# Two-layer hybrid network: S5 and short convolution, conformer convolution, gated FFNs

A Trainium2 kernel in Tile, and a series of changes to it. Each change is traced through the code, then its result is given.

The 1072 tokens are handled as two halves of 536 columns, and every dense product is three TensorE matmuls over high and low `F32R` parts made by `weight`, by `split` and, for the GLU input, by the loop that fills `yal`. The first layer mixes four S5 tiles (`u_tile`, `s5_const`, `s5_main`) with four short-convolution tiles (`z_tile`); the second mixes through `pw1`, the 31-tap `conv31` and `pw2`, and each layer ends in an `FFN` of 11 groups whose `down` adds into `xres`. Half-width tensors live in `NSLOT` buffers of one tag in pool `sl`, wider ones in four `big` buffers, weights in `wp`, small constants and states in `sm`, and matmul outputs in eight PSUM banks. `conv31` is a generator: `Filler` advances it at each `tick()`, so its instructions are written between those of a single-half FFN run, and `drain` issues what is left. Tile derives all semaphores from the accesses and gives each tile a slot at its first write.

## The inputs

The reference program's inputs, by name, type and shape:

~~~text
x_prompt: float32 [1, 1024, 1024]
x_sample: float32 [8, 4, 1024]
state_ssm_re: float32 [1, 8, 32, 64]
state_ssm_im: float32 [1, 8, 32, 64]
state_sconv: float32 [1, 8, 2, 512]
state_cconv: float32 [1, 8, 30, 1024]
state_ffn: float32 [2, 8, 2, 2816]
meta_tokens: float32 [16, 1024]
norm_mix: float32 [2, 1024]
norm_ffn: float32 [2, 1024]
norm_final: float32 [1024]
w_in_even: float32 [1, 1024, 2048]
ssm_lam_re: float32 [1, 32, 64]
ssm_lam_im: float32 [1, 32, 64]
ssm_log_dt: float32 [1, 32]
ssm_b_re: float32 [1, 32, 64, 16]
ssm_b_im: float32 [1, 32, 64, 16]
ssm_c_re: float32 [1, 32, 16, 64]
ssm_c_im: float32 [1, 32, 16, 64]
ssm_d: float32 [1, 512]
w_glu: float32 [1, 512, 512]
b_glu: float32 [1, 512]
w_sconv: float32 [1, 3, 512]
w_out_even: float32 [1, 1024, 1024]
w_conf_pw1: float32 [1, 1024, 2048]
b_conf_pw1: float32 [1, 2048]
w_conf_dw: float32 [1, 31, 1024]
conf_ln_g: float32 [1, 1024]
conf_ln_b: float32 [1, 1024]
w_conf_pw2: float32 [1, 1024, 1024]
b_conf_pw2: float32 [1, 1024]
w_ffn_up: float32 [2, 1024, 5632]
w_ffn_conv: float32 [2, 3, 2816]
w_ffn_down: float32 [2, 2816, 1024]
~~~

## The kernel

This version passes the check below.

~~~python
import math
from contextlib import ExitStack
import numpy as np
import concourse.bacc as bacc
import concourse.bass as bass
import concourse.tile as tile
from concourse import mybir
from concourse.bass_utils import run_bass_kernel_spmd
from concourse.masks import make_identity
F32 = mybir.dt.float32
F32R = mybir.dt.float32r
AF = mybir.ActivationFunctionType
ALU = mybir.AluOpType
PSUM = bass.MemoryType.PSUM
DRAM = bass.MemoryType.DRAM
P = 128
D = 1024
KT = D // P
NP_ = 1040
NS = 8
DS = 4
T = NP_ + NS * DS
HT = T // 2
HP1 = NP_ - HT
BLK = ((0, 272), (272, 264))
BOTH = (0, 1)
FF = 2816
FT = FF // P
Q = 8
NC = NP_ // Q
G = 32
GP = G // 2
ST = 64
SI = 16
UC = NC + 2 * NS
YC = NC + NS
APAD = 2 + NP_ + NS * 6
EPS = 1e-6
PI = math.pi
W31 = 30
MUL, ADD, SUB = ALU.mult, ALU.add, ALU.subtract
SPLIT0, SPLIT1 = 8, 8
NSLOT = 65
def build(nc, tc, ctx, a):
    sm = ctx.enter_context(tc.tile_pool(name="sm", bufs=1))
    sl = ctx.enter_context(tc.tile_pool(name="sl", bufs=1))
    wp = ctx.enter_context(tc.tile_pool(name="wp", bufs=3))
    ps = ctx.enter_context(tc.tile_pool(name="ps", bufs=8, space=PSUM))
    dr = ctx.enter_context(tc.tile_pool(name="dr", bufs=1, space=DRAM))
    V, A, PL, PE, SY = nc.vector, nc.scalar, nc.gpsimd, nc.tensor, nc.sync
    def slot(name, shape=None, dt=F32):
        shape = shape or [P, HT]
        assert math.prod(shape[1:]) <= 576
        t = sl.tile([P, 576], dt, tag="s", name=name, bufs=NSLOT)
        v = t[:shape[0], :math.prod(shape[1:])]
        if len(shape) > 2:
            n = " ".join(f"d{i}" for i in range(len(shape) - 1))
            v = v.rearrange(f"p ({n}) -> p {n}", **{f"d{i}": shape[i + 1] for i in range(len(shape) - 2)})
        return v
    def big(name, shape):
        n = math.prod(shape[1:])
        t = sl.tile([P, Q * UC], F32, tag="b", name=name, bufs=4)
        v = t[:shape[0], :n]
        if len(shape) > 2:
            n = " ".join(f"d{i}" for i in range(len(shape) - 1))
            v = v.rearrange(f"p ({n}) -> p {n}", **{f"d{i}": shape[i + 1] for i in range(len(shape) - 2)})
        return v
    def small(name, shape):
        return sm.tile(shape, F32, tag=name, name=name)
    def bank(name):
        return ps.tile([P, 512], F32, tag="ps", name=name)
    def load(name, shape):
        t = small(name, shape)
        SY.dma_start(t, a[name])
        return t
    def tt(o, x, y, op, e=V):
        e.tensor_tensor(o, x, y, op=op)
    def bc_(ap, n, shape):
        return ap.unsqueeze(n).to_broadcast(shape)
    state = dict(n=0, cyc=(V, PL))
    def weight(name, idx):
        raw = wp.tile([P, 1024], F32, tag="raw", name="raw", bufs=2)
        SY.dma_start(raw, a[name][idx])
        h = wp.tile([P, 1024], F32R, tag="wh", name="wh", bufs=3)
        l = wp.tile([P, 1024], F32R, tag="wl", name="wl", bufs=3)
        A.activation(h, raw, AF.Copy)
        e = state["cyc"][state["n"] % len(state["cyc"])]
        state["n"] += 1
        tt(l, raw, h.bitcast(F32), SUB, e)
        return h, l
    def dense(pairs, halves=BOTH):
        banks = {(hf, b): bank("mm") for hf in halves for b in range(2)}
        n = len(pairs)
        for k, (wh, wl, x) in enumerate(pairs):
            for i in range(3):
                for hf in halves:
                    xx = x[hf][1 if i == 1 else 0]
                    for b, (t0, n_) in enumerate(BLK):
                        PE.matmul(banks[hf, b][:, :n_], wl if i == 2 else wh, xx[:, t0:t0 + n_],
                                  start=(k == 0 and i == 0), stop=(k == n - 1 and i == 2))
        return banks
    def wslice(w, k):
        return w[0][:, k * P:(k + 1) * P], w[1][:, k * P:(k + 1) * P]
    def full_k(w, xs, halves=BOTH):
        return dense([wslice(w, k) + (xs[k],) for k in range(KT)], halves)
    def split(src, name, scale=None, eng=V):
        h = slot(name + "h", dt=F32R)
        l = slot(name + "l", dt=F32R)
        if scale is None:
            A.activation(h, src, AF.Copy)
            tt(l, src, h.bitcast(F32), SUB, eng)
        else:
            A.activation(h, src, AF.Copy, scale=scale)
            V.scalar_tensor_tensor(l, src, scale, h.bitcast(F32), op0=MUL, op1=SUB)
        return h, l
    def evac(dst, banks, hf, rs):
        for b, (t0, n) in enumerate(BLK):
            tt(dst[:, t0:t0 + n], banks[hf, b][:, :n], rs[hf][:, t0:t0 + n], MUL)
    ident = small("ident", [P, P])
    make_identity(nc, ident)
    ones = small("ones", [P, P])
    PL.memset(ones, 1.0 / D)
    eps = small("eps", [P, 1])
    PL.memset(eps, EPS)
    hpi = small("hpi", [P, 1])
    PL.memset(hpi, PI / 2)
    gam = load("gam", [P, 5, KT])
    class Filler:
        def __init__(self, gen, rate):
            self.gen, self.rate, self.due = gen, rate, 0.0
            state["fill"] = self
        def drain(self):
            state["fill"] = None
            for _ in self.gen:
                pass
    def tick():
        f = state.get("fill")
        if f:
            f.due += f.rate
            while f.due >= 1:
                f.due -= 1
                if next(f.gen, f) is f:
                    state["fill"] = None
                    return
    class Norm:
        def __init__(self):
            self.acc = {}
        def add(self, x, hf, eng=PL):
            sq = slot("sq")
            A.activation(sq, x, AF.Square)
            if hf not in self.acc:
                self.acc[hf] = sq
            else:
                tt(self.acc[hf], self.acc[hf], sq, ADD, eng)
        def rstd(self, hf):
            r = slot("rstd")
            for t0, n in BLK:
                b = bank("nrm")
                PE.matmul(b[:, :n], ones, self.acc[hf][:, t0:t0 + n], start=True, stop=True)
                A.activation(r[:, t0:t0 + n], b[:, :n], AF.Sqrt, bias=eps)
                V.reciprocal(r[:, t0:t0 + n], r[:, t0:t0 + n])
            return r
    w0 = weight("w_in", 0)
    xs = []
    nm = Norm()
    for k in range(KT):
        x = big("x", [P, T])
        A.dma_start(x, a["x"][:, k])
        xh = [x[:, hf * HT:(hf + 1) * HT] for hf in BOTH]
        xs.append([split(xh[hf], "xn", gam[:, 0, k:k + 1]) for hf in BOTH])
        for hf in BOTH:
            nm.add(xh[hf], hf, (V, PL)[hf])
    rstd = [nm.rstd(hf) for hf in BOTH]
    pk = slot("pk", [P, 36, GP])
    npk = [0]
    def carve(n):
        npk[0] += n
        return pk[:, npk[0] - n:npk[0]]
    lpk = carve(3)
    SY.dma_start(lpk, a["lpk"])
    lre, lim, ldt = [lpk[:, i] for i in range(3)]
    bcb, bcc = slot("bcb", [P, 2, GP, SI]), slot("bcc", [P, 2, GP, SI])
    SY.dma_start(bcb, a["bc"][:, 0:2])
    SY.dma_start(bcc, a["bc"][:, 2:4])
    dmat = load("dmat", [32, GP])
    dmask = load("dmask", [32, SI])
    h0 = load("h0", [P, 2, GP, NS])
    dt, are, aim, mag, rho, kk, aab = [carve(1)[:, 0] for _ in range(7)]
    A.activation(dt, ldt, AF.Exp)
    tt(are, lre, dt, MUL)
    tt(aim, lim, dt, MUL)
    A.activation(mag, are, AF.Exp)
    A.activation(rho, are, AF.Exp, scale=float(Q))
    MAGIC = 12582912.0
    V.tensor_scalar(kk, aim, 1.0 / (2 * PI), MAGIC, op0=MUL, op1=ADD)
    V.tensor_scalar(kk, kk, MAGIC, None, op0=SUB)
    c1 = 6.28125
    c2 = float(np.float32(np.round((2 * PI - c1) * 2 ** 20) / 2 ** 20))
    c3 = 2 * PI - c1 - c2
    for c in (c1, c2, c3):
        V.scalar_tensor_tensor(aim, kk, -c, aim, op0=MUL, op1=ADD)
    V.tensor_scalar(aim, aim, 3.1415925, -3.1415925, op0=ALU.min, op1=ALU.max)
    V.scalar_tensor_tensor(aab, aim, -1.0, aim, op0=MUL, op1=ALU.max)
    cs = carve(2)
    A.activation(cs[:, 1], aim, AF.Sin)
    A.activation(cs[:, 0], aab, AF.Sin, bias=hpi, scale=-1.0)
    t1, t2 = carve(4), carve(4)
    pk2 = slot("pk2", [P, 36, GP])
    pw = [pk2[:, 0:9], pk2[:, 9:18]]
    npw = pk2[:, 18:27]
    e2s = slot("e2", [P, 8, 2, GP])
    V.memset(pw[0][:, 0], 1.0)
    V.memset(pw[1][:, 0], 0.0)
    tt(pw[0][:, 1], mag, cs[:, 0], MUL)
    tt(pw[1][:, 1], mag, cs[:, 1], MUL)
    for n in (1, 2, 4):
        br, bi = [bc_(pw[c][:, n], 1, [P, n, GP]) for c in range(2)]
        ar, ai = pw[0][:, 1:1 + n], pw[1][:, 1:1 + n]
        tt(t1[:, :n], ar, br, MUL)
        tt(t2[:, :n], ai, bi, MUL)
        tt(pw[0][:, 1 + n:1 + 2 * n], t1[:, :n], t2[:, :n], SUB)
        tt(t1[:, :n], ar, bi, MUL)
        tt(t2[:, :n], ai, br, MUL)
        tt(pw[1][:, 1 + n:1 + 2 * n], t1[:, :n], t2[:, :n], ADD)
    V.tensor_scalar(npw, pw[1], -1.0, None, op0=MUL)
    def csquare(o, i):
        tt(t1[:, 0:2], i, i, MUL)
        tt(t1[:, 2], t1[:, 0], t1[:, 1], SUB)
        V.scalar_tensor_tensor(t1[:, 3], i[:, 0], 2.0, i[:, 1], op0=MUL, op1=MUL)
        tt(t2[:, 0:2], t1[:, 2:4], t1[:, 2:4], MUL)
        tt(t2[:, 2], t2[:, 0], t2[:, 1], ADD)
        V.tensor_scalar(t2[:, 3], t2[:, 2], -0.5, 1.5, op0=MUL, op1=ADD)
        tt(o, t1[:, 2:4], bc_(t2[:, 3], 1, [P, 2, GP]), MUL)
    cs2, cs4 = carve(2), carve(2)
    csquare(cs2, cs)
    csquare(cs4, cs2)
    csquare(e2s[:, 0], cs4)
    for i in range(1, 8):
        csquare(e2s[:, i], e2s[:, i - 1])
    nre = carve(1)[:, 0]
    V.tensor_scalar(nre, pw[0][:, 1], 1.0, None, op0=SUB)
    nim = pw[1][:, 1]
    tt(t1[:, 0], lre, lre, MUL)
    tt(t1[:, 1], lim, lim, MUL)
    tt(t1[:, 0], t1[:, 0], t1[:, 1], ADD)
    V.reciprocal(t1[:, 0], t1[:, 0])
    ff = carve(2)
    tt(t1[:, 1], nre, lre, MUL)
    tt(t1[:, 2], nim, lim, MUL)
    tt(t1[:, 1], t1[:, 1], t1[:, 2], ADD)
    tt(ff[:, 0], t1[:, 1], t1[:, 0], MUL)
    tt(t1[:, 1], nim, lre, MUL)
    tt(t1[:, 2], nre, lim, MUL)
    tt(t1[:, 1], t1[:, 1], t1[:, 2], SUB)
    tt(ff[:, 1], t1[:, 1], t1[:, 0], MUL)
    bb, bt = slot("bb", [P, 2, GP, SI]), slot("bt", [P, 2, GP, SI])
    fr, fi = [bc_(ff[:, c], 2, [P, GP, SI]) for c in range(2)]
    tt(bt[:, 0], bcb[:, 0], fr, MUL)
    tt(bt[:, 1], bcb[:, 1], fi, MUL)
    tt(bb[:, 0], bt[:, 0], bt[:, 1], SUB)
    tt(bt[:, 0], bcb[:, 1], fr, MUL)
    tt(bt[:, 1], bcb[:, 0], fi, MUL)
    tt(bb[:, 1], bt[:, 0], bt[:, 1], ADD)
    bd = [slot("bd", [P, GP, 2 * SI]) for _ in range(2)]
    for c in range(2):
        PL.memset(bd[c], 0.0)
        for g2 in range(2):
            hp = slice(g2 * ST, (g2 + 1) * ST)
            V.tensor_copy(bd[c][hp, :, g2 * SI:(g2 + 1) * SI], bb[hp, c])
    dm = small("dm", [32, GP, SI])
    tt(dm, bc_(dmat, 2, [32, GP, SI]), bc_(dmask, 1, [32, GP, SI]), MUL)
    pst = small("pst", [P, 2, GP])
    sst = small("sst", [P, 2, GP, NS])
    def s5_const(q):
        g0 = 4 * q
        gs = slice(g0, g0 + 4)
        x1, x2 = slot("x1", [P, 4, 9, SI]), slot("x2", [P, 4, 9, SI])
        vb = [slot("vb", [P, 4, Q, SI]) for _ in range(2)]
        pr, pi = [bc_(pw[c][:, 0:8, gs].rearrange("p n g -> p g n"), 3, [P, 4, Q, SI]) for c in range(2)]
        br, bi = [bc_(bb[:, c, gs], 2, [P, 4, Q, SI]) for c in range(2)]
        y1, y2 = x1[:, :, 0:8], x2[:, :, 0:8]
        tt(y1, pr, br, MUL)
        tt(y2, pi, bi, MUL)
        tt(vb[0], y1, y2, SUB)
        tt(y1, pr, bi, MUL)
        tt(y2, pi, br, MUL)
        tt(vb[1], y1, y2, ADD)
        ws = [slot("ws", [P, 4, P]) for _ in range(2)]
        for c in range(2):
            b = bank("tr")
            for g in range(4):
                PE.transpose(b[:, g * P:(g + 1) * P], vb[c][:, g].rearrange("p r i -> p (r i)"), ident)
            A.activation(ws[c].rearrange("p g m -> p (g m)"), b, AF.Copy)
        oc = [slot("oc", [P, 4, 9, SI]) for _ in range(2)]
        pr, pi, ni = [bc_(t[:, :, gs].rearrange("p n g -> p g n"), 3, [P, 4, 9, SI]) for t in (pw[0], pw[1], npw)]
        cr, ci = [bc_(bcc[:, c, gs], 2, [P, 4, 9, SI]) for c in range(2)]
        tt(x1, pr, cr, MUL)
        tt(x2, pi, ci, MUL)
        tt(oc[0], x1, x2, SUB)
        tt(x1, pr, ci, MUL)
        tt(x2, ni, cr, MUL)
        tt(oc[1], x2, x1, SUB)
        kp = big("kp", [32, 4, 240])
        PL.memset(kp[:, :, 0:112], 0.0)
        b = bank("kt")
        for g in range(4):
            for c in range(2):
                PE.matmul(b[0:32, g * P:(g + 1) * P], bd[c][:, g0 + g],
                          oc[c][:, g, 0:8].rearrange("p n o -> p (n o)"), start=(c == 0), stop=(c == 1))
        V.tensor_copy(kp[:, :, 112:240], b[0:32].rearrange("p (g n) -> p g n", g=4))
        tt(kp[:, :, 112:128], kp[:, :, 112:128], dm[:, gs], ADD)
        tm = big("tm", [P, 8, P])
        for r in range(Q):
            for g2 in range(2):
                SY.dma_start(tm[r * SI:(r + 1) * SI, g2:8:2], kp[g2 * SI:(g2 + 1) * SI, :, SI * r:SI * r + P])
        et = [slot("et", [P, 4, NC]) for _ in range(2)]
        V.memset(et[0][:, :, 0:1], 1.0)
        V.memset(et[1][:, :, 0:1], 0.0)
        n, i = 1, 0
        x1, x2 = [t.rearrange("p a b c -> p a (b c)") for t in (x1, x2)]
        while n < NC:
            m = min(n, NC - n)
            wr, wi = [bc_(e2s[:, i, c, gs], 2, [P, 4, m]) for c in range(2)]
            er, ei = et[0][:, :, 0:m], et[1][:, :, 0:m]
            y1, y2 = x1[:, :, 0:m], x2[:, :, 0:m]
            tt(y1, er, wr, MUL)
            tt(y2, ei, wi, MUL)
            tt(et[0][:, :, n:n + m], y1, y2, SUB)
            tt(y1, er, wi, MUL)
            tt(y2, ei, wr, MUL)
            tt(et[1][:, :, n:n + m], y1, y2, ADD)
            n, i = n + m, i + 1
        return ws, oc, tm, et
    du = [dr.tile([P, Q, UC], F32, tag=f"du{q}", name=f"du{q}") for q in range(4)]
    dy = [dr.tile([P, 8, YC], F32, tag=f"dy{q}", name=f"dy{q}") for q in range(4)]
    db = [dr.tile([P, T], F32, tag=f"db{q}", name=f"db{q}") for q in range(4)]
    def cj(t, hf, b):
        t0, n = BLK[b]
        n = min(n, (HT if hf == 0 else HP1) - t0)
        return t[:, t0:t0 + n].rearrange("p (c j) -> p c j", j=Q), (hf * HT + t0) // Q, n // Q
    def sj(t, o=HP1):
        return t[:, o:o + NS * DS].rearrange("p (s j) -> p s j", j=DS)
    SB = HP1 - BLK[1][0]
    def u_tile(q, w):
        banks = full_k(w, xs)
        up = big("up", [P, Q, UC])
        PL.memset(up[:, 0:4, 0:NS], 0.0)
        PL.memset(up[:, 4:8, NS + NC:], 0.0)
        for hf in BOTH:
            for b in range(2):
                r, c0, n = cj(rstd[hf], hf, b)
                tt(up[:, :, NS + c0:NS + c0 + n].rearrange("p j c -> p c j"),
                   banks[hf, b][:, :n * Q].rearrange("p (c j) -> p c j", j=Q), r, MUL)
        s, rs = sj(banks[1, 1], SB), sj(rstd[1])
        tt(up[:, 4:8, 0:NS].rearrange("p j c -> p c j"), s, rs, MUL)
        tt(up[:, 0:4, NS + NC:].rearrange("p j c -> p c j"), s, rs, MUL)
        SY.dma_start(du[q], up)
        u = big("u", [P, 8, UC])
        for r in range(Q):
            SY.dma_start(u[r * SI:(r + 1) * SI], du[q][:, Q - 1 - r].rearrange("(g i) c -> i g c", i=SI))
        return u
    def s5_main(q, u, cst):
        ws, oc, tm, et = cst
        gs = slice(4 * q, 4 * q + 4)
        s = [slot("ss", [P, 4, YC]) for _ in range(2)]
        for c in range(2):
            for gg in range(2):
                b = bank("s")
                bv = b[:, :2 * YC].rearrange("p (g n) -> p g n", g=2)
                for g in range(2):
                    for g2 in range(2):
                        gp = 2 * gg + g
                        PE.matmul(bv[g2 * ST:(g2 + 1) * ST, g], ws[c][:, gp, g2 * ST:(g2 + 1) * ST],
                                  u[:, 2 * gp + g2, 0:YC], start=True, stop=True)
                A.activation(s[c][:, 2 * gg:2 * gg + 2], bv, AF.Copy)
        sp = [t[:, :, NS:] for t in s]
        x1 = [slot("xa", [P, 4, NC]) for _ in range(2)]
        x2 = [slot("xb", [P, 4, NC]) for _ in range(2)]
        er, ei = et
        tt(x1[0], er, sp[0], MUL)
        tt(x1[1], er, sp[1], MUL)
        tt(x2[0], ei, sp[1], MUL)
        tt(x2[1], ei, sp[0], MUL)
        tt(x1[0], x1[0], x2[0], ADD)
        tt(x1[1], x1[1], x2[1], SUB)
        hp = [slot("hp", [P, 4, YC]) for _ in range(2)]
        for c in range(2):
            for g in range(4):
                V.tensor_tensor_scan(x2[c][:, g], rho[:, 4 * q + g:4 * q + g + 1].to_broadcast([P, NC]),
                                     x1[c][:, g], 0.0, op0=MUL, op1=ADD)
        tt(x1[0], er, x2[0], MUL)
        tt(x1[1], ei, x2[1], MUL)
        tt(hp[0][:, :, 1:1 + NC], x1[0], x1[1], SUB)
        tt(x1[0], er, x2[1], MUL)
        tt(x1[1], ei, x2[0], MUL)
        tt(hp[1][:, :, 1:1 + NC], x1[0], x1[1], ADD)
        for c in range(2):
            PL.memset(hp[c][:, :, 0:1], 0.0)
            PL.tensor_copy(pst[:, c, gs].unsqueeze(2), hp[c][:, :, NC:NC + 1])
            PL.tensor_copy(hp[c][:, :, NC:], h0[:, c, gs])
        p4r, p4i = [bc_(pw[c][:, 4, gs], 2, [P, 4, NS]) for c in range(2)]
        hr, hi = h0[:, 0, gs], h0[:, 1, gs]
        y1, y2 = x1[0][:, :, 0:NS], x1[1][:, :, 0:NS]
        tt(y1, p4r, hr, MUL)
        tt(y2, p4i, hi, MUL)
        tt(y1, y1, y2, SUB)
        tt(sst[:, 0, gs], y1, s[0][:, :, 0:NS], ADD)
        tt(y1, p4r, hi, MUL)
        tt(y2, p4i, hr, MUL)
        tt(y1, y1, y2, ADD)
        tt(sst[:, 1, gs], y1, s[1][:, :, 0:NS], ADD)
        for gg in range(2):
            y = slot("y", [P, 4, YC])
            for g2 in range(2):
                hs = slice(g2 * ST, (g2 + 1) * ST)
                b = bank("y")
                bv = b[:, :2 * YC].rearrange("p (g n) -> p g n", g=2)
                for i in range(2):
                    gp = 2 * gg + i
                    PE.matmul(bv[:, i], tm[:, 2 * gp + g2], u[:, 2 * gp + g2, NS:], start=True, stop=False)
                    for c in range(2):
                        PE.matmul(bv[:, i], oc[c][hs, gp, 1:9].rearrange("p n o -> p (n o)"), hp[c][hs, gp],
                                  start=False, stop=(c == 1))
                A.activation(y[:, g2:4:2], bv, AF.Gelu_apprx_tanh)
            SY.dma_start(dy[q][:, 4 * gg:4 * gg + 4], y)
    def conv3(dst, src, w, n):
        A.activation(dst[:, :n], src[:, 0:n], AF.Copy, scale=w[:, 0:1])
        for k in (1, 2):
            V.scalar_tensor_tensor(dst[:, :n], src[:, k:k + n], w[:, k:k + 1], dst[:, :n], op0=MUL, op1=ADD)
    def s6(t, n):
        return t[:, n:n + 6 * NS].rearrange("p (s j) -> p s j", j=6)
    def last2(t, n):
        return t[:, n - 6:n + 6 * NS].rearrange("p (s j) -> p s j", j=6)[:, :, 4:6]
    scin = load("sconv_in", [P, 4, NS, 2])
    scw = load("w_sconv", [P, 4, 3])
    scout = small("scout", [P, 4, NS + 1, 2])
    def z_tile(i):
        banks = full_k(weight("w_in", 4 + i), xs)
        xb = [slot("xb") for _ in BOTH]
        for hf in BOTH:
            evac(xb[hf], banks, hf, rstd)
        banks = full_k(weight("w_in", 12 + i), xs)
        gc = [slot("gc") for _ in BOTH]
        for hf in BOTH:
            evac(gc[hf], banks, hf, rstd)
        tp = big("tp", [P, APAD])
        PL.memset(tp[:, 0:2], 0.0)
        PL.tensor_copy(s6(tp, 2 + NP_)[:, :, 0:2], scin[:, i])
        tt(tp[:, 2:2 + HT], xb[0], gc[0], MUL)
        tt(tp[:, 2 + HT:2 + NP_], xb[1][:, :HP1], gc[1][:, :HP1], MUL)
        tt(s6(tp, 2 + NP_)[:, :, 2:6], sj(xb[1]), sj(gc[1]), MUL)
        PL.tensor_copy(scout[:, i], last2(tp, 2 + NP_))
        c = big("c", [P, APAD])
        conv3(c, tp, scw[:, i], APAD - 2)
        banks = full_k(weight("w_in", 8 + i), xs)
        gb = [slot("gb") for _ in BOTH]
        for hf in BOTH:
            evac(gb[hf], banks, hf, rstd)
        tt(gb[0], gb[0], c[:, :HT], MUL)
        tt(gb[1][:, :HP1], gb[1][:, :HP1], c[:, HT:NP_], MUL)
        tt(sj(gb[1]), sj(gb[1]), s6(c, 2 + NP_)[:, :, 0:4], MUL)
        for hf in BOTH:
            SY.dma_start(db[i][:, hf * HT:(hf + 1) * HT], gb[hf])
    us, csts = [u_tile(0, w0)], [s5_const(0)]
    for i in range(4):
        if i < 3:
            us.append(u_tile(i + 1, weight("w_in", i + 1)))
        s5_main(i, us[i], csts[i])
        if i < 3:
            csts.append(s5_const(i + 1))
        z_tile(i)
    SY.dma_start(a["o_pst"], pst)
    SY.dma_start(a["o_sst"], sst)
    SY.dma_start(a["o_sconv"], scout)
    ybs = []
    for i in range(4):
        r = []
        for hf in BOTH:
            yb = slot("yb")
            SY.dma_start(yb, db[i][:, hf * HT:(hf + 1) * HT])
            r.append(split(yb, "ybs"))
        ybs.append(r)
    bglu = load("b_glu", [P, 4])
    def views(yt, t, hf):
        c0, n = (0, HT // Q) if hf == 0 else (HT // Q, HP1 // Q)
        r = []
        for jh in range(2):
            o = t[:, :n * Q].rearrange("p (c j) -> p c j", j=Q)[:, :, 4 * jh:4 * jh + 4]
            r.append((yt[jh][:, :, c0:c0 + n].rearrange("p j c -> p c j"), o))
        if hf == 1:
            r.append((yt[0][:, :, NC:].rearrange("p j s -> p s j"), sj(t)))
        return r
    yat, yal = [], []
    for q in range(4):
        yt = []
        for jh in range(2):
            ya = slot("ya", [P, 4, YC])
            for j in range(4):
                jj = 4 * jh + j
                SY.dma_start(ya[:, j], dy[q][jj * SI:(jj + 1) * SI].rearrange("o g c -> g o c"))
            yt.append(ya)
        r = []
        for hf in BOTH:
            h, l = slot("yah", dt=F32R), slot("yal", dt=F32R)
            for src, o in views(yt, h, hf):
                A.activation(o, src, AF.Copy)
            for (src, o), (_, hh) in zip(views(yt, l, hf), views(yt, h, hf)):
                tt(o, src, hh.bitcast(F32), SUB)
            r.append((h, l))
        yat.append(yt)
        yal.append(r)
    yfs = []
    for m2 in range(2):
        w = weight("w_glu", m2)
        for m in range(2):
            mi = 2 * m2 + m
            banks = dense([wslice(w, m * 4 + k) + (yal[k],) for k in range(4)])
            r = []
            for hf in BOTH:
                sg = slot("sg")
                for b, (t0, n) in enumerate(BLK):
                    A.activation(sg[:, t0:t0 + n], banks[hf, b][:, :n], AF.Sigmoid, bias=bglu[:, mi:mi + 1])
                for src, o in views(yat[mi], sg, hf):
                    tt(o, src, o, MUL)
                r.append(split(sg, "yf"))
            yfs.append(r)
    def residual(get_pairs, done, xres, halves=BOTH, bias=None):
        for m in range(KT):
            banks = dense(get_pairs(m), halves)
            for hf in halves:
                x = xres[m][hf]
                for b, (t0, n) in enumerate(BLK):
                    if bias is None:
                        tt(x[:, t0:t0 + n], banks[hf, b][:, :n], x[:, t0:t0 + n], ADD)
                    else:
                        V.scalar_tensor_tensor(x[:, t0:t0 + n], banks[hf, b][:, :n], bias[:, m:m + 1],
                                               x[:, t0:t0 + n], op0=ADD, op1=ADD)
                if done:
                    done(m, x, hf)
            tick()
    def next_norm(gi):
        nm = Norm()
        xs = [[None, None] for _ in range(KT)]
        def done(m, x, hf):
            xs[m][hf] = split(x, "xn", gam[:, gi, m:m + 1])
            nm.add(x, hf)
        return nm, xs, done
    xres = []
    for m in range(KT):
        r = []
        for hf in BOTH:
            x = slot("xr")
            SY.dma_start(x, a["x"][:, m, hf * HT:(hf + 1) * HT])
            r.append(x)
        xres.append(r)
    nm, xs0, done = next_norm(2)
    kmap = ybs + yfs
    def pairs_out(m):
        w = weight("w_out", m)
        return [wslice(w, k) + (kmap[k],) for k in range(KT)]
    residual(pairs_out, done, xres)
    rs0 = [nm.rstd(hf) for hf in BOTH]
    class FFN:
        def __init__(self, layer, xs, rs):
            self.layer, self.xs, self.rs = layer, xs, rs
            self.fw = sm.tile([P, FT, 3], F32, tag="fw", name="fw")
            SY.dma_start(self.fw, a["w_fconv"][layer])
            self.fin = sm.tile([P, FT, NS, 2], F32, tag="fin", name="fin")
            SY.dma_start(self.fin, a["ffn_in"][layer])
            self.fout = sm.tile([P, FT, NS + 1, 2], F32, tag="fout", name="fout")
            self.carry = sm.tile([P, FT, 2], F32, tag="carry", name="carry")
        def up(self, f, halves):
            rs, fw = self.rs, self.fw[:, f]
            banks = full_k(weight("w_up", (self.layer * FT + f) * 2), self.xs, halves)
            ap = big("ap", [P, APAD])
            first = halves[0] == 0
            if first:
                PL.memset(ap[:, 0:2], 0.0)
            else:
                PL.tensor_copy(ap[:, 0:2], self.carry[:, f])
            o = 2
            for hf in halves:
                for b, (t0, n) in enumerate(BLK):
                    n = min(n, (HT if hf == 0 else HP1) - t0)
                    tt(ap[:, o:o + n], banks[hf, b][:, :n], rs[hf][:, t0:t0 + n], MUL)
                    o += n
            n = o - 2
            if 1 in halves:
                PL.tensor_copy(s6(ap, o)[:, :, 0:2], self.fin[:, f])
                tt(s6(ap, o)[:, :, 2:6], sj(banks[1, 1], SB), sj(rs[1]), MUL)
                PL.tensor_copy(self.fout[:, f], last2(ap, o))
                n = o - 2 + 6 * NS
            else:
                PL.tensor_copy(self.carry[:, f], ap[:, HT:HT + 2])
            c = big("c", [P, APAD])
            conv3(c, ap, fw, n)
            tick()
            s = {}
            p = 0
            for hf in halves:
                s[hf] = slot("s")
                m = HT if hf == 0 else HP1
                A.activation(s[hf][:, :m], c[:, p:p + m], AF.Silu)
                p += m
                if hf == 1:
                    A.activation(sj(s[1]), s6(c, p + 2)[:, :, 0:4], AF.Silu)
                tt(s[hf], s[hf], rs[hf], MUL, PL)
            banks = full_k(weight("w_up", (self.layer * FT + f) * 2 + 1), self.xs, halves)
            r = {}
            for hf in halves:
                for b, (t0, n) in enumerate(BLK):
                    tt(s[hf][:, t0:t0 + n], banks[hf, b][:, :n], s[hf][:, t0:t0 + n], MUL)
                r[hf] = split(s[hf], "h")
            tick()
            return r
        def down(self, g, hs, halves, done):
            ws = [weight("w_down", self.layer * FT + 2 * g + i) for i in range(2)]
            residual(lambda m: [wslice(ws[i], m) + (hs[i],) for i in range(2)], done, xres, halves)
        def run(self, groups, halves, done=None):
            hs = [self.up(2 * groups[0], halves), self.up(2 * groups[0] + 1, halves)]
            for i, g in enumerate(groups):
                more = i + 1 < len(groups)
                nxt = [self.up(2 * groups[i + 1], halves)] if more else []
                self.down(g, hs, halves, None if more else done)
                if more:
                    nxt.append(self.up(2 * groups[i + 1] + 1, halves))
                hs = nxt
        def finish(self):
            SY.dma_start(a["o_ffn"][self.layer], self.fout)
    NG = FT // 2
    f0 = FFN(0, xs0, rs0)
    nm1, xs1, done1 = next_norm(1)
    rs1 = [None, None]
    if NG - SPLIT0:
        f0.run(list(range(NG - SPLIT0)), BOTH)
    gl = list(range(NG - SPLIT0, NG))
    f0.run(gl, (0,), done1)
    rs1[0] = nm1.rstd(0)
    bp1 = load("b_pw1", [P, 2, KT])
    cw = load("w_dw", [P, KT, 31])
    lng, lnb = load("ln_g", [P, KT]), load("ln_b", [P, KT])
    bp2 = load("b_pw2", [P, KT])
    vps = [[None, None] for _ in range(KT)]
    vss = [None] * KT
    def pw1(hf):
        for i in range(KT):
            banks = full_k(weight("w_pw1", KT + i), xs1, (hf,))
            sg = slot("sg")
            evac(sg, banks, hf, rs1)
            A.activation(sg, sg, AF.Sigmoid, bias=bp1[:, 1, i:i + 1])
            banks = full_k(weight("w_pw1", i), xs1, (hf,))
            aa = slot("aa")
            evac(aa, banks, hf, rs1)
            n = HT if hf == 0 else HP1
            vp = slot("vp", [P, W31 + n])
            vps[i][hf] = vp
            if hf == 0:
                PL.memset(vp[:, 0:W31], 0.0)
            else:
                PL.tensor_copy(vp[:, 0:W31], vps[i][0][:, HT:HT + W31])
            b = bp1[:, 0, i:i + 1]
            V.scalar_tensor_tensor(vp[:, W31:], aa[:, :n], b, sg[:, :n], op0=ADD, op1=MUL)
            if hf == 1:
                vs = slot("vs", [P, NS, W31 + DS])
                vss[i] = vs
                SY.dma_start(vs[:, :, 0:W31], a["cconv_in"][:, i])
                V.scalar_tensor_tensor(vs[:, :, W31:], sj(aa), b, sj(sg), op0=ADD, op1=MUL)
                SY.dma_start(a["o_cp"][:, i], vp[:, HP1:])
                SY.dma_start(a["o_cs"][:, i], vs[:, :, DS:])
    def conv31(hf, out):
        cts = []
        n = HT if hf == 0 else HP1
        for i in range(KT):
            c = slot("cv")
            vp = vps[i][hf]
            V.tensor_scalar(c[:, :n], vp[:, 0:n], cw[:, i, 0:1], None, op0=MUL)
            for k in range(1, 31):
                V.scalar_tensor_tensor(c[:, :n], vp[:, k:k + n], cw[:, i, k:k + 1], c[:, :n], op0=MUL, op1=ADD)
                yield
            if hf == 1:
                for s0 in (0, 4):
                    win = slot("win", [P, 4, DS, 31])
                    for j in range(DS):
                        tt(win[:, :, j], vss[i][:, s0:s0 + 4, j:j + 31], bc_(cw[:, i], 1, [P, 4, 31]), MUL, PL)
                    V.tensor_reduce(sj(c)[:, s0:s0 + 4], win, axis=mybir.AxisListType.X, op=ADD)
                yield
            cts.append(c)
        def mean(ts):
            acc = slot("lacc")
            tt(acc, ts[0], ts[1], ADD, PL)
            for t in ts[2:]:
                tt(acc, acc, t, ADD, PL)
            r = []
            for t0, n in BLK:
                b = bank("mu")
                PE.matmul(b[:, :n], ones, acc[:, t0:t0 + n], start=True, stop=True)
                r.append(b)
            return r
        mu = mean(cts)
        mus = slot("mus")
        for b, (t0, n) in enumerate(BLK):
            A.activation(mus[:, t0:t0 + n], mu[b][:, :n], AF.Copy)
        acc = None
        for i in range(KT):
            tt(cts[i], cts[i], mus, SUB)
            sq = slot("sq")
            A.activation(sq, cts[i], AF.Square)
            if acc is None:
                acc = sq
            else:
                tt(acc, acc, sq, ADD, PL)
            yield
        lr = slot("lr")
        for t0, n in BLK:
            b = bank("va")
            PE.matmul(b[:, :n], ones, acc[:, t0:t0 + n], start=True, stop=True)
            A.activation(lr[:, t0:t0 + n], b[:, :n], AF.Sqrt, bias=eps)
            V.reciprocal(lr[:, t0:t0 + n], lr[:, t0:t0 + n])
        for i in range(KT):
            tt(cts[i], cts[i], lr, MUL, PL)
            A.activation(cts[i], cts[i], AF.Silu, scale=lng[:, i:i + 1], bias=lnb[:, i:i + 1])
            out.append(split(cts[i], "cs"))
            yield
    def pw2(hf, cs_, done):
        def pairs_pw2(m):
            w = weight("w_pw2", m)
            return [wslice(w, k) + ({hf: cs_[k]},) for k in range(KT)]
        residual(pairs_pw2, done, xres, (hf,), bp2)
    pw1(0)
    csA, csB = [], []
    fill = Filler(conv31(0, csA), 270 / (SPLIT0 * 12))
    f0.run(gl, (1,), done1)
    rs1[1] = nm1.rstd(1)
    f0.finish()
    fill.drain()
    pw1(1)
    nm2, xs2, done2 = next_norm(3)
    pw2(0, csA, done2)
    rs2 = [nm2.rstd(0), None]
    f1 = FFN(1, xs2, rs2)
    gl = list(range(SPLIT1))
    fill = Filler(conv31(1, csB), 290 / (SPLIT1 * 12))
    f1.run(gl, (0,))
    fill.drain()
    pw2(1, csB, done2)
    rs2[1] = nm2.rstd(1)
    f1.run(gl, (1,))
    nm4 = Norm()
    f1.run(list(range(SPLIT1, NG)), BOTH, lambda m, x, hf: nm4.add(x, hf))
    f1.finish()
    for hf in BOTH:
        r = nm4.rstd(hf)
        for m in range(KT):
            x = xres[m][hf]
            V.scalar_tensor_tensor(x, x, gam[:, 4, m:m + 1], r, op0=MUL, op1=MUL)
            SY.dma_start(a["o_y"][:, m, hf * HT:(hf + 1) * HT], x)
def tiles(w):
    w = np.asarray(w)
    k, m = w.shape
    return np.ascontiguousarray(w.reshape(k // P, P, m // P, P).transpose(2, 1, 0, 3)).reshape(m // P, P, -1)
def pairs(v):
    v = np.asarray(v)
    v = v.reshape((G // 2, 2 * ST) + v.shape[2:])
    return np.ascontiguousarray(np.moveaxis(v, 1, 0))
_OUTS = {
    "o_y": (P, KT, T), "o_pst": (P, 2, G // 2), "o_sst": (P, 2, G // 2, NS), "o_sconv": (P, 4, NS + 1, 2),
    "o_cp": (P, KT, 30), "o_cs": (P, KT, NS, 30), "o_ffn": (2, P, FT, NS + 1, 2),
}
def layout(i):
    i = {k: np.asarray(v) for k, v in i.items()}
    d = {}
    x = np.concatenate([i["meta_tokens"], i["x_prompt"][0], i["x_sample"].reshape(-1, D)], 0)
    d["x"] = np.ascontiguousarray(x.T.reshape(KT, P, T).transpose(1, 0, 2))
    g = np.stack([i["norm_mix"][0], i["norm_mix"][1], i["norm_ffn"][0], i["norm_ffn"][1], i["norm_final"]])
    d["gam"] = np.ascontiguousarray(g.reshape(5, KT, P).transpose(2, 0, 1))
    d["lpk"] = np.ascontiguousarray(np.stack([
        pairs(i["ssm_lam_re"][0]), pairs(i["ssm_lam_im"][0]),
        pairs(np.repeat(i["ssm_log_dt"][0][:, None], ST, 1))], 1))
    d["bc"] = np.ascontiguousarray(np.stack([
        pairs(i["ssm_b_re"][0]), pairs(i["ssm_b_im"][0]),
        pairs(i["ssm_c_re"][0].transpose(0, 2, 1)), pairs(i["ssm_c_im"][0].transpose(0, 2, 1))], 1))
    d["dmat"] = np.ascontiguousarray(i["ssm_d"][0].reshape(G // 2, 32).T)
    d["dmask"] = np.tile(np.eye(SI, dtype=np.float32), (2, 1))
    d["h0"] = np.ascontiguousarray(np.stack([
        pairs(i["state_ssm_re"][0].transpose(1, 2, 0)), pairs(i["state_ssm_im"][0].transpose(1, 2, 0))], 1))
    d["w_in"] = tiles(i["w_in_even"][0])
    d["sconv_in"] = np.ascontiguousarray(i["state_sconv"][0].reshape(NS, 2, 4, P).transpose(3, 2, 0, 1))
    d["w_sconv"] = np.ascontiguousarray(i["w_sconv"][0].reshape(3, 4, P).transpose(2, 1, 0))
    d["w_glu"] = np.ascontiguousarray(tiles(i["w_glu"][0]).reshape(2, 2, P, 512).transpose(0, 2, 1, 3)).reshape(2, P, 1024)
    d["b_glu"] = np.ascontiguousarray(i["b_glu"][0].reshape(4, P).T)
    wo = i["w_out_even"][0]
    d["w_out"] = tiles(np.concatenate([wo[512:], wo[:512]], 0))
    wu = i["w_ffn_up"].reshape(2, KT, P, 2, FT, P).transpose(0, 4, 3, 2, 1, 5)
    d["w_up"] = np.ascontiguousarray(wu).reshape(2 * FT * 2, P, 1024)
    d["w_down"] = np.ascontiguousarray(i["w_ffn_down"].reshape(2 * FT, P, 1024))
    d["w_fconv"] = np.ascontiguousarray(i["w_ffn_conv"].reshape(2, 3, FT, P).transpose(0, 3, 2, 1))
    d["ffn_in"] = np.ascontiguousarray(i["state_ffn"].reshape(2, NS, 2, FT, P).transpose(0, 4, 3, 1, 2))
    d["w_pw1"] = tiles(i["w_conf_pw1"][0])
    d["b_pw1"] = np.ascontiguousarray(i["b_conf_pw1"][0].reshape(2, KT, P).transpose(2, 0, 1))
    d["w_dw"] = np.ascontiguousarray(i["w_conf_dw"][0].reshape(31, KT, P).transpose(2, 1, 0))
    for n, s in (("ln_g", "conf_ln_g"), ("ln_b", "conf_ln_b"), ("b_pw2", "b_conf_pw2")):
        d[n] = np.ascontiguousarray(i[s][0].reshape(KT, P).T)
    d["w_pw2"] = tiles(i["w_conf_pw2"][0])
    d["cconv_in"] = np.ascontiguousarray(i["state_cconv"][0].reshape(NS, 30, KT, P).transpose(3, 2, 0, 1))
    return d
def kernel(**inputs):
    d = layout(inputs)
    nc = bacc.Bacc("TRN2", target_bir_lowering=False, num_devices=1)
    a = {k: nc.dram_tensor(k, v.shape, mybir.dt.from_np(v.dtype), kind="ExternalInput").ap() for k, v in d.items()}
    for k, s in _OUTS.items():
        a[k] = nc.dram_tensor(k, s, F32, kind="ExternalOutput").ap()
    with tile.TileContext(nc) as tc, ExitStack() as ctx:
        build(nc, tc, ctx, a)
    r = run_bass_kernel_spmd(nc, [d], core_ids=[0]).results[0]
    y = r["o_y"].transpose(1, 0, 2).reshape(D, T).T
    y_p = np.ascontiguousarray(y[16:NP_])[None]
    y_s = np.ascontiguousarray(y[NP_:]).reshape(NS, DS, D)
    ps_ = r["o_pst"].transpose(1, 2, 0).reshape(2, 1, 1, G, ST)
    ss_ = r["o_sst"].transpose(1, 3, 2, 0).reshape(2, 1, NS, G, ST)
    sc = r["o_sconv"].transpose(2, 3, 1, 0).reshape(NS + 1, 2, 512)
    cp = r["o_cp"].transpose(2, 1, 0).reshape(1, 1, 30, D)
    cs = r["o_cs"].transpose(2, 3, 1, 0).reshape(1, NS, 30, D)
    fo = r["o_ffn"].transpose(0, 3, 4, 2, 1).reshape(2, NS + 1, 2, FF)
    c = np.ascontiguousarray
    return (y_p, y_s, c(ps_[0]), c(ps_[1]), c(sc[None, 0:1]), c(cp), c(fo[:, 0:1]),
            c(ss_[0]), c(ss_[1]), c(sc[None, 1:]), c(cs), c(fo[:, 1:]))
~~~

## The check

Each version is built for the chip and then run in the instruction-level simulator with its race detector on. The run must end, and the outputs must be finite and agree with the reference within bounds. A version can fail by a data race (a PSUM bank conflict among them), a semaphore race, a deadlock, NaN or inf, wrong values, a read of memory that it has not written, or a refusal by the build. The simulator fills memory that was never written with NaN and refuses most reads of bytes that still belong to an earlier tile. Tile gives a tile its slot at its first write; tiles of one tag take their slots in the order in which the code first writes them, while other ready work may be reordered; a deadlock over slots is found when the kernel is built.

## Change 1, to the kernel above

~~~diff
--- before.py
+++ after.py
@@ -39,7 +39,7 @@
 PI = math.pi
 W31 = 30
 MUL, ADD, SUB = ALU.mult, ALU.add, ALU.subtract
-SPLIT0, SPLIT1 = 8, 8
+SPLIT0, SPLIT1 = 5, 5
 NSLOT = 65
 def build(nc, tc, ctx, a):
     sm = ctx.enter_context(tc.tile_pool(name="sm", bufs=1))
~~~

This lowers `SPLIT0` and `SPLIT1` from 8 to 5, so fewer FFN groups run one half at a time and each `Filler` advances `conv31` faster per `tick()`. Two things are to be checked: whether every group still runs once per half, with `carry` written before it is read, and whether the `slot` tiles of `conv31`, first written at the new points, can all be placed in `NSLOT` slots.

`NG` is 11, so in `f0` the `BOTH` run takes groups 0 to 5 and `gl` holds 6 to 10, run once with `(0,)` and once with `(1,)`. In `f1`, `gl` is 0 to 4 for each half and `range(SPLIT1, NG)` is 5 to 10. Each half therefore meets all 11 groups once. `carry[:, f]` is written only in the `(0,)` pass and read only in the later `(1,)` pass of the same `f`, and Tile orders that read after the write.

The `(1,)` run of `f0` has 60 ticks at 4.5 steps. Live there are 16 `xs0`, 1 `rs0`, 16 `xres` and 8 `vps` tiles, 41 in all. `up` and `hs` add at most 7 and the taps 8 `cv`: 56. Step 241, the first with `mean`, falls in the last `down`, where `xs0` and `rs0` are finished: 24 + 4 `hs` + 16 `xs1` + 2 `sq` + at most 18 for `conv31` is 64. In `f1` the run starts from at most 49 + 7 + `cv` + `win`, 58, and each finished channel ends a `vps` and a `vss` tile; the splits reach 33 + 4 `hs` + 18, 55. All stay within 65.

Verdict: it passes the check.

Result: the version passed the check.

## Change 2, on top of change 1

~~~diff
--- before.py
+++ after.py
@@ -40,7 +40,7 @@
 W31 = 30
 MUL, ADD, SUB = ALU.mult, ALU.add, ALU.subtract
 SPLIT0, SPLIT1 = 5, 5
-NSLOT = 65
+NSLOT = 66
 def build(nc, tc, ctx, a):
     sm = ctx.enter_context(tc.tile_pool(name="sm", bufs=1))
     sl = ctx.enter_context(tc.tile_pool(name="sl", bufs=1))
@@ -125,23 +125,6 @@
     hpi = small("hpi", [P, 1])
     PL.memset(hpi, PI / 2)
     gam = load("gam", [P, 5, KT])
-    class Filler:
-        def __init__(self, gen, rate):
-            self.gen, self.rate, self.due = gen, rate, 0.0
-            state["fill"] = self
-        def drain(self):
-            state["fill"] = None
-            for _ in self.gen:
-                pass
-    def tick():
-        f = state.get("fill")
-        if f:
-            f.due += f.rate
-            while f.due >= 1:
-                f.due -= 1
-                if next(f.gen, f) is f:
-                    state["fill"] = None
-                    return
     class Norm:
         def __init__(self):
             self.acc = {}
@@ -161,15 +144,18 @@
                 V.reciprocal(r[:, t0:t0 + n], r[:, t0:t0 + n])
             return r
     w0 = weight("w_in", 0)
+    xraw = []
     xs = []
+    for k in range(KT):
+        x = [slot("x"), slot("x")]
+        for hf in BOTH:
+            SY.dma_start(x[hf], a["x"][:, k, hf * HT:(hf + 1) * HT])
+        xs.append([split(x[hf], "xn", gam[:, 0, k:k + 1]) for hf in BOTH])
+        xraw.append(x)
     nm = Norm()
     for k in range(KT):
-        x = big("x", [P, T])
-        A.dma_start(x, a["x"][:, k])
-        xh = [x[:, hf * HT:(hf + 1) * HT] for hf in BOTH]
-        xs.append([split(xh[hf], "xn", gam[:, 0, k:k + 1]) for hf in BOTH])
-        for hf in BOTH:
-            nm.add(xh[hf], hf, (V, PL)[hf])
+        for hf in BOTH:
+            nm.add(xraw[k][hf], hf)
     rstd = [nm.rstd(hf) for hf in BOTH]
     pk = slot("pk", [P, 36, GP])
     npk = [0]
@@ -537,7 +523,6 @@
                                                x[:, t0:t0 + n], op0=ADD, op1=ADD)
                 if done:
                     done(m, x, hf)
-            tick()
     def next_norm(gi):
         nm = Norm()
         xs = [[None, None] for _ in range(KT)]
@@ -594,7 +579,6 @@
                 PL.tensor_copy(self.carry[:, f], ap[:, HT:HT + 2])
             c = big("c", [P, APAD])
             conv3(c, ap, fw, n)
-            tick()
             s = {}
             p = 0
             for hf in halves:
@@ -611,7 +595,6 @@
                 for b, (t0, n) in enumerate(BLK):
                     tt(s[hf][:, t0:t0 + n], banks[hf, b][:, :n], s[hf][:, t0:t0 + n], MUL)
                 r[hf] = split(s[hf], "h")
-            tick()
             return r
         def down(self, g, hs, halves, done):
             ws = [weight("w_down", self.layer * FT + 2 * g + i) for i in range(2)]
@@ -667,7 +650,7 @@
                 V.scalar_tensor_tensor(vs[:, :, W31:], sj(aa), b, sj(sg), op0=ADD, op1=MUL)
                 SY.dma_start(a["o_cp"][:, i], vp[:, HP1:])
                 SY.dma_start(a["o_cs"][:, i], vs[:, :, DS:])
-    def conv31(hf, out):
+    def conv31(hf):
         cts = []
         n = HT if hf == 0 else HP1
         for i in range(KT):
@@ -676,14 +659,12 @@
             V.tensor_scalar(c[:, :n], vp[:, 0:n], cw[:, i, 0:1], None, op0=MUL)
             for k in range(1, 31):
                 V.scalar_tensor_tensor(c[:, :n], vp[:, k:k + n], cw[:, i, k:k + 1], c[:, :n], op0=MUL, op1=ADD)
-                yield
             if hf == 1:
                 for s0 in (0, 4):
                     win = slot("win", [P, 4, DS, 31])
                     for j in range(DS):
                         tt(win[:, :, j], vss[i][:, s0:s0 + 4, j:j + 31], bc_(cw[:, i], 1, [P, 4, 31]), MUL, PL)
                     V.tensor_reduce(sj(c)[:, s0:s0 + 4], win, axis=mybir.AxisListType.X, op=ADD)
-                yield
             cts.append(c)
         def mean(ts):
             acc = slot("lacc")
@@ -709,39 +690,36 @@
                 acc = sq
             else:
                 tt(acc, acc, sq, ADD, PL)
-            yield
         lr = slot("lr")
         for t0, n in BLK:
             b = bank("va")
             PE.matmul(b[:, :n], ones, acc[:, t0:t0 + n], start=True, stop=True)
             A.activation(lr[:, t0:t0 + n], b[:, :n], AF.Sqrt, bias=eps)
             V.reciprocal(lr[:, t0:t0 + n], lr[:, t0:t0 + n])
+        r = []
         for i in range(KT):
             tt(cts[i], cts[i], lr, MUL, PL)
             A.activation(cts[i], cts[i], AF.Silu, scale=lng[:, i:i + 1], bias=lnb[:, i:i + 1])
-            out.append(split(cts[i], "cs"))
-            yield
+            r.append(split(cts[i], "cs"))
+        return r
     def pw2(hf, cs_, done):
         def pairs_pw2(m):
             w = weight("w_pw2", m)
             return [wslice(w, k) + ({hf: cs_[k]},) for k in range(KT)]
         residual(pairs_pw2, done, xres, (hf,), bp2)
     pw1(0)
-    csA, csB = [], []
-    fill = Filler(conv31(0, csA), 270 / (SPLIT0 * 12))
     f0.run(gl, (1,), done1)
     rs1[1] = nm1.rstd(1)
     f0.finish()
-    fill.drain()
+    csA = conv31(0)
     pw1(1)
     nm2, xs2, done2 = next_norm(3)
     pw2(0, csA, done2)
     rs2 = [nm2.rstd(0), None]
     f1 = FFN(1, xs2, rs2)
     gl = list(range(SPLIT1))
-    fill = Filler(conv31(1, csB), 290 / (SPLIT1 * 12))
     f1.run(gl, (0,))
-    fill.drain()
+    csB = conv31(1)
     pw2(1, csB, done2)
     rs2[1] = nm2.rstd(1)
     f1.run(gl, (1,))
~~~

This removes `Filler` and `tick`, makes `conv31` a plain function that returns its list, loads the input into `slot` tiles instead of `big` ones, and sets `NSLOT` to 66. Two things are to be checked: whether 66 slots fit in SBUF beside the `sm`, `wp` and `big` tiles, and whether the `slot` tiles of the new input load and the uninterleaved `conv31` can all be placed in order.

A `slot` tile is 576 fp32, 2304 bytes per partition, so 66 take 152064. The four `big` buffers hold `Q * UC` = 1168 fp32 each, 18688 bytes together, and pool `sl` is 170752. In `sm`, the tiles `ident`, `ones`, `h0`, `dm`, `sst`, `fin`, `fout` and `cw` make 8080 bytes and the others 1632, which is 9712 without any padding. Pool `wp` needs two `raw`, three `wh` and three `wl` tiles of 4096 bytes, 32768. The Trainium skill, page "SBUF — State Buffer", gives 224 KiB per partition less 16 KiB of DMA scratch: about 208 KiB. After `sm` and `sl` at most about 32,500 remain, less than the 32768 that `wp` needs.

The order of first writes is no obstacle. The input load holds at most 49 slots, as with 16 `x`, 32 `xn` and one `sq`. `conv31(0)` runs beside 16 `xres`, 16 `xs1`, 1 `rs1` and 8 `vps` and holds at most 18 itself, 59. What breaks is the memory: with `sm` and `sl` laid down, pool `wp` has no room.

Verdict: the build refuses it.

Result: the version was refused by the build.

~~~text
ValueError: Not enough space for pool "wp" with 32 kb per partition, max_allocated=0 in MemoryType.SB. There was 31.46875 kb per partition left
  Pool allocated at kernel.py:47
  line 790, in kernel: with tile.TileContext(nc) as tc, ExitStack() as ctx:
~~~

## Change 3, to the kernel above

~~~diff
--- before.py
+++ after.py
@@ -683,7 +683,6 @@
                     for j in range(DS):
                         tt(win[:, :, j], vss[i][:, s0:s0 + 4, j:j + 31], bc_(cw[:, i], 1, [P, 4, 31]), MUL, PL)
                     V.tensor_reduce(sj(c)[:, s0:s0 + 4], win, axis=mybir.AxisListType.X, op=ADD)
-                yield
             cts.append(c)
         def mean(ts):
             acc = slot("lacc")
@@ -709,7 +708,6 @@
                 acc = sq
             else:
                 tt(acc, acc, sq, ADD, PL)
-            yield
         lr = slot("lr")
         for t0, n in BLK:
             b = bank("va")
~~~

This removes two `yield` statements from `conv31`, one after the `win` reductions and one in the loop that squares `cts`, so the generator takes fewer, longer steps. Two things are to be checked: whether the step from the last tap through `mean`, the squares and `lr` can get its slots and PSUM banks where it is now issued, and whether `csA` and `csB` are complete before `pw2` reads them.

`conv31` now yields after 8 × 30 taps and after 8 splits, 248 times; step 241 runs from the last tap through `mean`, the squares and `lr` to the first split. The 96 ticks of `f0.run(gl, (1,), done1)` advance 2.8125 steps each, so it falls in tick 86, which closes the next-to-last `down`. Live there are 16 `xs0`, 1 `rs0`, 16 `xres`, 8 `vps` and 2 tiles of the next group, 43. The step holds at most 11: eight `cv`, `mus` and two `sq`. The next splits raise this to 43 + 14 = 57; once `xs0` is finished, the last `down` needs at most 24 + 4 + 16 + 2 + 16 = 62. In `f1` the step falls in tick 80, and 33 + 6 `hs` + 18 is 57. All fit in 65. Each `tick()` stands after the reads of its `dense` banks, so the two `mu` banks find eight free.

The generators are exhausted at ticks 89 and 83, each after eight `out.append` calls. `fill.drain()` stands before each `pw2` in any case, so `csA` and `csB` are complete.

Verdict: it passes the check.

Result: the version passed the check.

## Change 4, to the kernel above

~~~diff
--- before.py
+++ after.py
@@ -537,7 +537,6 @@
                                                x[:, t0:t0 + n], op0=ADD, op1=ADD)
                 if done:
                     done(m, x, hf)
-            tick()
     def next_norm(gi):
         nm = Norm()
         xs = [[None, None] for _ in range(KT)]
@@ -594,7 +593,6 @@
                 PL.tensor_copy(self.carry[:, f], ap[:, HT:HT + 2])
             c = big("c", [P, APAD])
             conv3(c, ap, fw, n)
-            tick()
             s = {}
             p = 0
             for hf in halves:
~~~

This removes `tick()` from `residual` and from the middle of `FFN.up`, leaving only the call at the end of `up`, so fewer `conv31` steps are interleaved. Two things are to be checked: whether `fill.drain()` issues all remaining `conv31` steps before `csA` and `csB` are read, and whether the `slot` tiles first written in that drain fit beside the live `xs1`, `xs2`, `xres`, `vps` and `vss` tiles.

Each `up` now ticks once, so eight groups give 16 ticks. In `f0.run(gl, (1,), done1)` they advance 16 × 2.8125 = 45 of the 256 steps of `conv31(0)`; in `f1.run(gl, (0,))` they advance 48 of the 264 of `conv31(1)`. `drain` clears `state["fill"]` and runs `for _ in self.gen:` to exhaustion, through all eight `out.append` calls. The first drain stands before `pw1(1)` and `pw2(0, csA, done2)`, the second before `pw2(1, csB, done2)`, so both lists hold eight pairs when they are read.

At the first drain `xs0` is finished and 16 `xs1`, 1 `rs1`, 16 `xres` and 8 `vps` are live, 41. `conv31` itself holds at most 11 through the squares (eight `cv`, `mus`, two `sq`) and 18 at the last split (16 `cs`, one `cv`, `lr`), so the peak is 59. At the second drain 16 `xres`, 16 `xs2` and 1 `rs2` make 33. Channel 0 is through, so 7 `vps`, 7 `vss`, two `cv` and one `win` bring 50. Each later channel ends two tiles for one `cv`, and the last split needs 33 + 18 = 51. Both drains fit in 65.

Verdict: it passes the check.

Result: the version passed the check.

## Change 5, on top of change 1

~~~diff
--- before.py
+++ after.py
@@ -611,7 +611,6 @@
                 for b, (t0, n) in enumerate(BLK):
                     tt(s[hf][:, t0:t0 + n], banks[hf, b][:, :n], s[hf][:, t0:t0 + n], MUL)
                 r[hf] = split(s[hf], "h")
-            tick()
             return r
         def down(self, g, hs, halves, done):
             ws = [weight("w_down", self.layer * FT + 2 * g + i) for i in range(2)]
@@ -683,7 +682,6 @@
                     for j in range(DS):
                         tt(win[:, :, j], vss[i][:, s0:s0 + 4, j:j + 31], bc_(cw[:, i], 1, [P, 4, 31]), MUL, PL)
                     V.tensor_reduce(sj(c)[:, s0:s0 + 4], win, axis=mybir.AxisListType.X, op=ADD)
-                yield
             cts.append(c)
         def mean(ts):
             acc = slot("lacc")
@@ -709,7 +707,6 @@
                 acc = sq
             else:
                 tt(acc, acc, sq, ADD, PL)
-            yield
         lr = slot("lr")
         for t0, n in BLK:
             b = bank("va")
~~~

This removes the `tick()` at the end of `FFN.up` and two `yield` statements in `conv31`, so there are fewer ticks and the normalization work runs in longer steps. Two things are to be checked: whether the `slot` tiles and PSUM banks of `conv31` can be had at the points where its steps now fall, and whether `fill.drain()` completes `csA` and `csB` before `pw2` reads them.

Per group the ticks are now one in each of two `up` calls and eight in `residual`, so five groups give 50. In `f0.run(gl, (1,), done1)` they advance 50 × 4.5 = 225 steps, all among the 240 taps. The run holds 41 long-lived tiles (`xs0`, `rs0`, `xres`, `vps`), 7 of `up` and `hs`, and 8 `cv`: 56. The drain meets 16 `xs1`, 1 `rs1`, 16 `xres` and 8 `vps`, and `conv31` holds at most 18: 59. In `f1` the start needs 49 + 7 + `cv` + `win`, 58. Its 50 ticks reach step 241, so the long step comes in the last tick, after `hs` is read: 33 + 11 is 44, and the splits left to the drain reach 51. All are within 65. Both kinds of tick stand after the reads of the `dense` banks, so the two `mu` banks and then each `va` bank find room among eight.

`drain` runs `for _ in self.gen:` to the end, so by then all eight `out.append` calls have been made. It stands before `pw2(0, csA, done2)` and again before `pw2(1, csB, done2)`, so both lists are complete.

Verdict: it passes the check.

Result: the version passed the check.

## Change 6, on top of change 5

~~~diff
--- before.py
+++ after.py
@@ -125,23 +125,6 @@
     hpi = small("hpi", [P, 1])
     PL.memset(hpi, PI / 2)
     gam = load("gam", [P, 5, KT])
-    class Filler:
-        def __init__(self, gen, rate):
-            self.gen, self.rate, self.due = gen, rate, 0.0
-            state["fill"] = self
-        def drain(self):
-            state["fill"] = None
-            for _ in self.gen:
-                pass
-    def tick():
-        f = state.get("fill")
-        if f:
-            f.due += f.rate
-            while f.due >= 1:
-                f.due -= 1
-                if next(f.gen, f) is f:
-                    state["fill"] = None
-                    return
     class Norm:
         def __init__(self):
             self.acc = {}
@@ -161,15 +144,18 @@
                 V.reciprocal(r[:, t0:t0 + n], r[:, t0:t0 + n])
             return r
     w0 = weight("w_in", 0)
+    xraw = []
     xs = []
+    for k in range(KT):
+        x = [slot("x"), slot("x")]
+        for hf in BOTH:
+            SY.dma_start(x[hf], a["x"][:, k, hf * HT:(hf + 1) * HT])
+        xs.append([split(x[hf], "xn", gam[:, 0, k:k + 1]) for hf in BOTH])
+        xraw.append(x)
     nm = Norm()
     for k in range(KT):
-        x = big("x", [P, T])
-        A.dma_start(x, a["x"][:, k])
-        xh = [x[:, hf * HT:(hf + 1) * HT] for hf in BOTH]
-        xs.append([split(xh[hf], "xn", gam[:, 0, k:k + 1]) for hf in BOTH])
-        for hf in BOTH:
-            nm.add(xh[hf], hf, (V, PL)[hf])
+        for hf in BOTH:
+            nm.add(xraw[k][hf], hf)
     rstd = [nm.rstd(hf) for hf in BOTH]
     pk = slot("pk", [P, 36, GP])
     npk = [0]
@@ -537,7 +523,6 @@
                                                x[:, t0:t0 + n], op0=ADD, op1=ADD)
                 if done:
                     done(m, x, hf)
-            tick()
     def next_norm(gi):
         nm = Norm()
         xs = [[None, None] for _ in range(KT)]
@@ -594,7 +579,6 @@
                 PL.tensor_copy(self.carry[:, f], ap[:, HT:HT + 2])
             c = big("c", [P, APAD])
             conv3(c, ap, fw, n)
-            tick()
             s = {}
             p = 0
             for hf in halves:
@@ -666,7 +650,7 @@
                 V.scalar_tensor_tensor(vs[:, :, W31:], sj(aa), b, sj(sg), op0=ADD, op1=MUL)
                 SY.dma_start(a["o_cp"][:, i], vp[:, HP1:])
                 SY.dma_start(a["o_cs"][:, i], vs[:, :, DS:])
-    def conv31(hf, out):
+    def conv31(hf):
         cts = []
         n = HT if hf == 0 else HP1
         for i in range(KT):
@@ -675,7 +659,6 @@
             V.tensor_scalar(c[:, :n], vp[:, 0:n], cw[:, i, 0:1], None, op0=MUL)
             for k in range(1, 31):
                 V.scalar_tensor_tensor(c[:, :n], vp[:, k:k + n], cw[:, i, k:k + 1], c[:, :n], op0=MUL, op1=ADD)
-                yield
             if hf == 1:
                 for s0 in (0, 4):
                     win = slot("win", [P, 4, DS, 31])
@@ -716,29 +699,26 @@
         for i in range(KT):
             tt(cts[i], cts[i], lr, MUL, PL)
             A.activation(cts[i], cts[i], AF.Silu, scale=lng[:, i:i + 1], bias=lnb[:, i:i + 1])
-            out.append(split(cts[i], "cs"))
-            yield
+            r.append(split(cts[i], "cs"))
+        return r
     def pw2(hf, cs_, done):
         def pairs_pw2(m):
             w = weight("w_pw2", m)
             return [wslice(w, k) + ({hf: cs_[k]},) for k in range(KT)]
         residual(pairs_pw2, done, xres, (hf,), bp2)
     pw1(0)
-    csA, csB = [], []
-    fill = Filler(conv31(0, csA), 270 / (SPLIT0 * 12))
     f0.run(gl, (1,), done1)
     rs1[1] = nm1.rstd(1)
     f0.finish()
-    fill.drain()
+    csA = conv31(0)
     pw1(1)
     nm2, xs2, done2 = next_norm(3)
     pw2(0, csA, done2)
     rs2 = [nm2.rstd(0), None]
     f1 = FFN(1, xs2, rs2)
     gl = list(range(SPLIT1))
-    fill = Filler(conv31(1, csB), 290 / (SPLIT1 * 12))
     f1.run(gl, (0,))
-    fill.drain()
+    csB = conv31(1)
     pw2(1, csB, done2)
     rs2[1] = nm2.rstd(1)
     f1.run(gl, (1,))
~~~

This removes `Filler`, `tick` and the remaining `yield` statements, makes `conv31` a plain function returning `r`, and loads the input into `slot` tiles, with `NSLOT` kept at 65. Two things are to be checked: whether 65 slots suffice for the input load and the uninterleaved `conv31`, and whether the `r` that `conv31` appends to and returns holds exactly the eight `split` pairs of that call.

The input load writes 16 `x` and 32 `xn` tiles, then the first `sq`, and each `Square` ends an `x` tile: at most 49 slots. `conv31(0)` runs beside 16 `xs1`, 1 `rs1`, 16 `xres` and 8 `vps` and holds at most 18 itself, 59. Both fit in 65.

In `conv31` the loop now says `r.append(split(cts[i], "cs"))` and then `return r`, but nothing in `conv31` itself binds `r`; the `r = []` inside `mean` is local to `mean`. The name therefore resolves to the `r` of `build`, last bound in the loop that fills `xres`, where it is the list appended as `xres[7]`. That list already holds two `xr` tiles, so `csA` has ten entries and `csA[0]` is the plain `[P, HT]` view `xres[7][0]` in place of a pair.

`pw2(0, csA, done2)` puts it in `{hf: cs_[k]}` at `k` = 0. In `dense`, `x[hf][1 if i == 1 else 0]` then indexes the view itself and takes row 0, one dimension, and `xx[:, t0:t0 + n_]` asks for two. The trace stops there, before slots are placed and before `conv31(1)` could append eight more entries to the same list.

Verdict: the build refuses it.

Result: the version was refused by the build.

~~~text
IndexError: too many indices for AP: access pattern is 1-dimensional, but 2 were indexed
  line 716, in build: pw2(0, csA, done2)
  line 708, in pw2: residual(pairs_pw2, done, xres, (hf,), bp2)
  line 515, in residual: banks = dense(get_pairs(m), halves)
  line 99, in dense: PE.matmul(banks[hf, b][:, :n_], wl if i == 2 else wh, xx[:, t0:t0 + n_],
~~~
